# Staged prefetch of expert weights through two spare SBUF buffers with a GpSimd copy, and the activation arena re-laid to make room

A Trainium2 kernel in raw Bass, reviewed for correctness before it was run.

## The reference

~~~python
import jax, jax.numpy as jnp
from jax import lax
import numpy as np
D_MODEL = 1024
BATCH = 1
SEQ = 256
DEPTH = 1
HEAD_DIM = 64
DIL_GROUPS = ((128, 1), (512, 4), (2048, 16))
DIL_HEADS_PER_GROUP = 4
DIL_HEADS = DIL_HEADS_PER_GROUP * len(DIL_GROUPS)
DIL_OUT = DIL_HEADS_PER_GROUP * HEAD_DIM
SB_HEADS = 8
SB_OUT = SB_HEADS * HEAD_DIM
ROPE_THETA = 500000.0
ROPE_DIMS = HEAD_DIM // 4
Q_BLOCK = 128
N_EXPERTS = 32
TOP_K = 4
D_EXPERT = D_MODEL
SWIGLU_ALPHA = 1.702
SWIGLU_LIMIT = 7.0
MOE_BLOCK = 256
NORM_EPS = 1e-6
NEG_INF = -1e30
IN_COLS = 3 * DIL_HEADS * HEAD_DIM + 3 * SB_HEADS * HEAD_DIM + 2 * D_MODEL
kernel_name = "hybrid_dilated_stickbreaking_moe_layer"
def rms_norm(x, gain):
    xf = x.astype(jnp.float32)
    y = xf * lax.rsqrt(jnp.mean(xf * xf, axis=-1, keepdims=True) + NORM_EPS)
    return (y * gain.astype(jnp.float32)).astype(x.dtype)
def partial_rope(t, positions):
    half = ROPE_DIMS // 2
    inv_freq = ROPE_THETA ** (-(jnp.arange(half, dtype=jnp.float32) * 2.0 / ROPE_DIMS))
    ang = positions.astype(jnp.float32)[..., None] * inv_freq
    cos = jnp.cos(ang)[:, :, None, :]
    sin = jnp.sin(ang)[:, :, None, :]
    tr = t[..., :ROPE_DIMS].astype(jnp.float32)
    t1, t2 = tr[..., :half], tr[..., half:]
    rot = jnp.concatenate([t1 * cos - t2 * sin, t2 * cos + t1 * sin], axis=-1)
    return jnp.concatenate([rot.astype(t.dtype), t[..., ROPE_DIMS:]], axis=-1)
def dilated_group_attention(q, k, v, window, dilation):
    b, s, h, hd = q.shape
    r = dilation
    n_back = window // dilation
    length = s // r
    nb = -(-length // Q_BLOCK)
    lp = nb * Q_BLOCK
    def to_sub(t):
        t = t.reshape(b, length, r, h, hd).transpose(0, 2, 1, 3, 4)
        t = jnp.pad(t, ((0, 0), (0, 0), (0, lp - length), (0, 0), (0, 0)))
        return t.reshape(b, r, nb, Q_BLOCK, h, hd).astype(jnp.float32)
    def with_prev(t):
        prev = jnp.pad(t, ((0, 0), (0, 0), (1, 0), (0, 0), (0, 0), (0, 0)))[:, :, :-1]
        return jnp.concatenate([prev, t], axis=3)
    qs = to_sub(q)
    kc = with_prev(to_sub(k))
    vc = with_prev(to_sub(v))
    scores = jnp.einsum('brnqhd,brnkhd->brnhqk', qs, kc) * (hd ** -0.5)
    blk = jnp.arange(nb)[:, None, None]
    qi = jnp.arange(Q_BLOCK)[None, :, None] + Q_BLOCK
    ki = jnp.arange(2 * Q_BLOCK)[None, None, :]
    dist = qi - ki
    valid = (dist >= 0) & (dist <= n_back) & (blk * Q_BLOCK + ki - Q_BLOCK >= 0)
    scores = jnp.where(valid[None, None, :, None], scores, NEG_INF)
    m = jnp.max(scores, axis=-1, keepdims=True)
    p = jnp.exp(scores - m)
    den = jnp.sum(p, axis=-1)
    out = jnp.einsum('brnhqk,brnkhd->brnqhd', p, vc) / jnp.swapaxes(den, -1, -2)[..., None]
    lse = jnp.swapaxes(m[..., 0] + jnp.log(den), -1, -2)
    def from_sub(t):
        t = t.reshape((b, r, lp) + t.shape[4:])[:, :, :length]
        return jnp.swapaxes(t, 1, 2).reshape((b, s) + t.shape[3:])
    return from_sub(out), from_sub(lse)
def dilated_mixture(q, k, v):
    outs, lses = [], []
    for g, (window, dilation) in enumerate(DIL_GROUPS):
        sl = slice(g * DIL_HEADS_PER_GROUP, (g + 1) * DIL_HEADS_PER_GROUP)
        o, l = dilated_group_attention(q[:, :, sl], k[:, :, sl], v[:, :, sl], window, dilation)
        outs.append(o)
        lses.append(l)
    outs = jnp.stack(outs)
    alpha = jax.nn.softmax(jnp.stack(lses), axis=0)
    return jnp.sum(alpha[..., None] * outs, axis=0)
def stick_breaking_attention(q, k, v):
    b, s, h, hd = q.shape
    nb = s // Q_BLOCK
    qb = jnp.moveaxis(q.reshape(b, nb, Q_BLOCK, h, hd), 1, 0).astype(jnp.float32)
    kf = k.astype(jnp.float32)
    vf = v.astype(jnp.float32)
    key_idx = jnp.arange(s)
    def one_block(args):
        q_blk, i = args
        z = jnp.einsum('bqhd,bkhd->bhqk', q_blk, kf) * (hd ** -0.5)
        t = i * Q_BLOCK + jnp.arange(Q_BLOCK)
        causal = key_idx[None, :] < t[:, None]
        log_beta = jax.nn.log_sigmoid(z)
        log_not = jnp.where(causal, -jax.nn.softplus(z), 0.0)
        suffix = lax.cumsum(log_not, axis=3, reverse=True) - log_not
        weights = jnp.where(causal, jnp.exp(log_beta + suffix), 0.0)
        return jnp.einsum('bhqk,bkhd->bqhd', weights, vf)
    out = lax.map(one_block, (qb, jnp.arange(nb)))
    return jnp.moveaxis(out, 0, 1).reshape(b, s, h, hd)
def hybrid_mixer(h, positions, w_in, w_branch_a, w_branch_b, w_out):
    b, s, _ = h.shape
    widths = [DIL_HEADS * HEAD_DIM] * 3 + [SB_HEADS * HEAD_DIM] * 3 + [D_MODEL, D_MODEL]
    cuts = [int(v) for v in np.cumsum(widths)[:-1]]
    proj = h @ w_in
    qa, ka, va, qb, kb, vb, ga, gb = jnp.split(proj, cuts, axis=-1)
    qa = partial_rope(qa.reshape(b, s, DIL_HEADS, HEAD_DIM), positions)
    ka = partial_rope(ka.reshape(b, s, DIL_HEADS, HEAD_DIM), positions)
    va = va.reshape(b, s, DIL_HEADS, HEAD_DIM)
    ya = dilated_mixture(qa, ka, va).reshape(b, s, DIL_OUT).astype(h.dtype) @ w_branch_a
    yb = stick_breaking_attention(qb.reshape(b, s, SB_HEADS, HEAD_DIM),
                                  kb.reshape(b, s, SB_HEADS, HEAD_DIM),
                                  vb.reshape(b, s, SB_HEADS, HEAD_DIM)).reshape(b, s, SB_OUT).astype(h.dtype) @ w_branch_b
    merged = jax.nn.sigmoid(ga) * ya + jax.nn.sigmoid(gb) * yb
    return merged @ w_out
def clamped_swiglu(hu):
    x_glu = jnp.minimum(hu[..., ::2], SWIGLU_LIMIT)
    x_lin = jnp.clip(hu[..., 1::2], -SWIGLU_LIMIT, SWIGLU_LIMIT)
    return x_glu * jax.nn.sigmoid(SWIGLU_ALPHA * x_glu) * (x_lin + 1.0)
def moe_ffn(h, w_router, b_router, w_up, b_up, w_down, b_down):
    b, s, d = h.shape
    n_tok = b * s
    xf = h.reshape(n_tok, d)
    logits = (xf @ w_router + b_router).astype(jnp.float32)
    top_val, top_idx = lax.top_k(logits, TOP_K)
    top_w = jax.nn.softmax(top_val, axis=-1)
    n_assign = n_tok * TOP_K
    flat_e = top_idx.reshape(-1)
    flat_tok = jnp.arange(n_assign, dtype=jnp.int32) // TOP_K
    order = jnp.argsort(flat_e, stable=True)
    e_sorted = flat_e[order]
    counts = jnp.bincount(flat_e, length=N_EXPERTS)
    padded = (counts + MOE_BLOCK - 1) // MOE_BLOCK * MOE_BLOCK
    pad_end = jnp.cumsum(padded)
    pad_start = pad_end - padded
    start = jnp.cumsum(counts) - counts
    dest = pad_start[e_sorted] + jnp.arange(n_assign) - start[e_sorted]
    n_blocks = -(-n_assign // MOE_BLOCK) + N_EXPERTS
    n_slots = n_blocks * MOE_BLOCK
    tok_buf = jnp.full((n_slots,), n_tok, jnp.int32).at[dest].set(flat_tok[order])
    gate_buf = jnp.zeros((n_slots,), jnp.float32).at[dest].set(top_w.reshape(-1)[order])
    block_expert = jnp.minimum(jnp.searchsorted(pad_end, jnp.arange(n_blocks) * MOE_BLOCK, side='right'),
                               N_EXPERTS - 1)
    x_pad = jnp.concatenate([xf, jnp.zeros((1, d), xf.dtype)], axis=0)
    def expert_chunk(args):
        toks, e = args
        hu = x_pad[toks] @ w_up[e] + b_up[e]
        return clamped_swiglu(hu) @ w_down[e] + b_down[e]
    ys = lax.map(expert_chunk, (tok_buf.reshape(n_blocks, MOE_BLOCK), block_expert))
    ys = ys.reshape(n_slots, d).astype(jnp.float32) * gate_buf[:, None]
    out = jnp.zeros((n_tok + 1, d), jnp.float32).at[tok_buf].add(ys)[:n_tok]
    return out.reshape(b, s, d).astype(h.dtype)
def setup_inputs(seed: int = 0) -> dict:
    key = jax.random.key(seed)
    ks = jax.random.split(key, 24)
    def normal(k, shape, scale):
        return jax.random.normal(k, shape, jnp.float32) * scale
    L, D, E, F = DEPTH, D_MODEL, N_EXPERTS, D_EXPERT
    positions = (jnp.arange(SEQ, dtype=jnp.int32)[None, :]
                 + jax.random.randint(ks[2], (BATCH, 1), 0, 4096, dtype=jnp.int32))
    return {
        "x": normal(ks[0], (BATCH, SEQ, D), 1.0),
        "c": normal(ks[1], (BATCH, D), 1.0),
        "positions": positions,
        "ada_w": normal(ks[3], (L, D, 6 * D), D ** -0.5),
        "ada_b": normal(ks[4], (L, 6 * D), 0.01),
        "norm_mix_pre": 1.0 + normal(ks[5], (L, D), 0.05),
        "norm_mix_post": 1.0 + normal(ks[6], (L, D), 0.05),
        "norm_ffn_pre": 1.0 + normal(ks[7], (L, D), 0.05),
        "norm_ffn_post": 1.0 + normal(ks[8], (L, D), 0.05),
        "w_in": normal(ks[9], (L, D, IN_COLS), D ** -0.5),
        "w_branch_a": normal(ks[10], (L, DIL_OUT, D), DIL_OUT ** -0.5),
        "w_branch_b": normal(ks[11], (L, SB_OUT, D), SB_OUT ** -0.5),
        "w_out": normal(ks[12], (L, D, D), D ** -0.5),
        "w_router": normal(ks[13], (L, D, E), D ** -0.5),
        "b_router": normal(ks[14], (L, E), 0.01),
        "w_up": normal(ks[15], (L, E, D, 2 * F), D ** -0.5),
        "b_up": normal(ks[16], (L, E, 2 * F), 0.01),
        "w_down": normal(ks[17], (L, E, F, D), F ** -0.5),
        "b_down": normal(ks[18], (L, E, D), 0.01),
    }
def reference(x, c, positions, ada_w, ada_b, norm_mix_pre, norm_mix_post, norm_ffn_pre, norm_ffn_post,
              w_in, w_branch_a, w_branch_b, w_out, w_router, b_router, w_up, b_up, w_down, b_down):
    for layer in range(DEPTH):
        mod = (jax.nn.silu(c) @ ada_w[layer] + ada_b[layer]).astype(x.dtype)
        shift1, scale1, gate1, shift2, scale2, gate2 = jnp.split(mod[:, None, :], 6, axis=-1)
        h = rms_norm(x, norm_mix_pre[layer]) * (1.0 + scale1) + shift1
        y = hybrid_mixer(h, positions, w_in[layer], w_branch_a[layer], w_branch_b[layer], w_out[layer])
        x = (x + gate1 * rms_norm(y, norm_mix_post[layer])).astype(x.dtype)
        h = rms_norm(x, norm_ffn_pre[layer]) * (1.0 + scale2) + shift2
        y = moe_ffn(h, w_router[layer], b_router[layer], w_up[layer], b_up[layer], w_down[layer], b_down[layer])
        x = (x + gate2 * rms_norm(y, norm_ffn_post[layer])).astype(x.dtype)
    return x
_drawn_inputs = setup_inputs
def setup_inputs(seed=0):
    import zlib
    import numpy as np
    out = dict(_drawn_inputs(seed))
    spreads = {}
    factors = {'b_up': 8.0, 'b_down': 8.0}
    for name, (base, spread) in spreads.items():
        noise = np.random.default_rng([zlib.crc32(name.encode()), seed]).standard_normal(out[name].shape)
        drawn = base * np.exp(spread * noise) if base else spread * noise
        out[name] = __import__('jax').numpy.asarray(drawn.astype(out[name].dtype))
    for name, factor in factors.items():
        out[name] = (out[name] * factor).astype(out[name].dtype)
    return out
~~~

## The kernel before

This version passed the check below.

Parts that the change does not touch are left out, as marked.

~~~python
from contextlib import ExitStack
import numpy as np
import concourse.bass as bass
from concourse import mybir
ALU = mybir.AluOpType
ACT = mybir.ActivationFunctionType
F32 = mybir.dt.float32
I32 = mybir.dt.int32
AX_X = mybir.AxisListType.X
ds = bass.ds
P = 128
D = 1024
KT = D // P
T = 256
TT = T // P
HD = 64
NG, SLOTS = 3, 4
DIL_W = NG * SLOTS * HD
SB_H = 8
SB_W = SB_H * HD
QA, KA, VA = 0, DIL_W, 2 * DIL_W
QB = 3 * DIL_W
KB, VB = QB + SB_W, QB + 2 * SB_W
GA = QB + 3 * SB_W
GB = GA + D
HALF = 8
E = 32
TOPK = 4
F = 1024
FT = F // P
LIMIT, ALPHA = 7.0, 1.702
EPS = 1e-6
SCALE = HD ** -0.5
NEG = -1e30
CW = 512
DQ = D // 4
RING = 6
PASSES = [[(4, 0)], [(2, 0)], [(2, 0), (4, 64)], [(1, 0)],
          [(1, 0), (4, 128)], [(1, 0), (2, 128)], [(1, 0), (1, 128)]]
CLASS_FROM = [33, 65, 97, 129, 161, 193]
NC = len(PASSES)
QUARTERS = 4
BEHIND = (1, 2, 4, 3, 5, 6)
SPILLED = [0, 0, 0, 0, 1, 2, 4]
TURN_BANKS = [[6], [4], [4, 5], [4, 6], [4, 5, 6], [4, 5, 6], [4, 5, 6, 7]]
GATHER_BANKS = [(5, 7), (6, 7), (7, 6), (5, 7), (7, 3), (7, 3), (3, 2)]
FIRST_BANKS = (4, 5)
EXTRA_BANKS = [[], [], [], [], [4], [4], [4, 5]]
MAX_X = 2
DOWN_BANKS = [[[4]], [[5]], [[4], [5]], [[4, 6]], [[4, 5], [6]], [[4, 5], [6]], [[4, 5], [6, 7]]]
MAX_U, MAX_T, MAX_D = 8, 4, 4
TRI = 384
def up_units(k):
    out = []
    banks = [4, 5, 6, 7, 3, 2, 1, 0]
    for p, (G, _) in enumerate(PASSES[k]):
        each = 2 * F // G
        w = min(CW, each)
        for j in range(each // w):
            out.append((p, banks[len(out)], w, [g * each + j * CW for g in range(G)], j * CW // 2))
    return out
def down_tiles(k, p):
    each = KT // PASSES[k][p][0]
    return [(i % each, i // each) for i in range(FT)]
C_ID = 0
C_EPS = C_ID + P
C_SEL = C_EPS + 1
C_FREQ = C_SEL + 1
C_COLS = C_FREQ + HALF
R_ADAB, R_G = 0, 48
R_C = R_G + 4 * KT
R_N = R_C + KT
C_FIRST = C_COLS + R_N
C_ONE, C_LE, C_GE, C_ST, C_NG, C_IOTA = (C_FIRST + i * P for i in range(6))
C_MASK = C_IOTA + T
C_I32 = C_MASK + NG * P + NG * T
C_I64 = C_I32 + P
C_STACK = C_I64 + P
C_RANK = C_STACK + E
C_NUM = C_RANK + E
C_W = C_NUM + 1
LATE_W = CW + DQ + KT * E + E
# ... lines 83 to 118 left out
class Units:
# ... lines 120 to 122 left out
        self.place[name] = (bank, self.count[bank])
        self.count[bank] += 1
    def bank(self, name):
        return self.place[name][0]
    def wait_free(self, eng, name):
        b, n = self.place[name]
        if not isinstance(n, int) or n > 0:
            eng.wait_ge(self.free[b], n)
    def wait_full(self, eng, name):
        b, n = self.place[name]
        eng.wait_ge(self.full[b], n + 1)
    def wait_read(self, eng, name):
        b, n = self.place[name]
        eng.wait_ge(self.free[b], n + 1)
def layer_kernel(nc, a, out):
    ctx = ExitStack()
    with ctx:
        def sb(name, width, dt=F32, rows=P):
            return ctx.enter_context(nc.sbuf_tensor(name, [rows, width], dt))
        def sem(name):
            return ctx.enter_context(nc.semaphore(name))
        ring = sb("ring", RING * KT * CW)
        cst = sb("cst", C_W)
        x_res = sb("x_res", TT * D)
        hT = sb("hT", KT * T)
        area = sb("area", TT * D + 14848)
        yaT = sb("yaT", 2 * T)
        ybT = sb("ybT", 4 * T)
        grow = sb("grow", D)
        late = sb("late", LATE_W)
        silu_rep = sb("silu_rep", KT * 32)
        mod = sb("mod", 48)
        small = sb("small", 96)
        rope = sb("rope", 6 * TT * HALF)
        pos_i = sb("pos_i", TT, I32)
        order_i = sb("order_i", 2 * (E + 1), I32)
        xn = area[:, 0:TT * D]
        arena = area[:, TT * D:]
        cols = cst[:, C_COLS:C_COLS + R_N]
        bup, b_down_sb = late[:, 0:CW], late[:, CW:CW + DQ]
        w_router_sb, b_router_sb = late[:, CW + DQ:LATE_W - E], late[0:1, LATE_W - E:LATE_W]
        ident = cst[:, C_ID:C_ID + P]
        ones = cst[:, C_ONE:C_ONE + P]
        tri_le = cst[:, C_LE:C_LE + P]
        tri_ge = cst[:, C_GE:C_GE + P]
        iota = cst[:, C_IOTA:C_IOTA + T]
        def slot(g):
            s = g % RING
            return ring[:, s * KT * CW:(s + 1) * KT * CW]
        def chunk(g, width=CW, kt=KT):
            return slot(g)[:, 0:kt * width].rearrange("p (k n) -> p k n", k=kt)
        x3 = x_res[:, :].rearrange("p (t d) -> p t d", t=TT)
        kept = xn[:, :].rearrange("p (b n) -> p b n", n=CW)
        xn3 = xn[:, :].rearrange("p (t d) -> p t d", t=TT)
        hT3 = hT[:, :].rearrange("p (k t) -> p k t", k=KT)
        def region(at, shape):
            n = int(np.prod(shape))
            v = arena[:, at:at + n]
            if len(shape) == 2:
                v = v.rearrange("p (x y) -> p x y", x=shape[0])
            elif len(shape) == 3:
                v = v.rearrange("p (x y z) -> p x y z", x=shape[0], y=shape[1])
            return v
        qk = region(0, (TT, 2 * DIL_W))
        vtok = region(3072, (TT, DIL_W + SB_W))
        qkT = region(5632, (12, T))
        sbT = region(8704, (8, T))
        gates = region(10752, (16, T))
        sbw = region(10752, (10, TRI))
        prob = xn[:, 0:NG * P + NG * T]
        def sb_weight(h):
            if h % 4 < 2:
                return sbw[:, 4 + h % 4, :]
            return xn[:, NG * TRI + h % 2 * TRI:NG * TRI + (h % 2 + 1) * TRI]
        def qk_blocks(u):
            return (4 * (u % 3) + u // 3, 4 * (u % 3) + u // 3 + 2)
        probT = region(8704, (NG, TRI))
        probT2 = region(2048, (2, TRI))
        def dil_weight(i, g):
            if i % 2 == 0:
                return probT[:, g, :]
            return probT2[:, g, :] if g < 2 else xn[:, NG * TRI:NG * TRI + TRI]
        merged = region(5632, (KT, T))
        brw = region(7680, (4, T))
        XT = region(2048, (KT, T))
        hid = region(4096, (2, F))
        hidT = region(6144, (2, F))
        Y = hid
        S = region(10240, (TT, T))
        Sg = region(10752, (2, TT * P))
        GT = region(11264, (2, T))
        xw = region(11776, (8, T))
        pick = yaT[:, :].rearrange("p (c m) -> p c m", c=4)
        lg = region(13824, (8, TT * E))
        posm = region(14336, (TT, E + 1))
        gate = region(14336 + 2 * (E + 1), (TT, E + 1))
        top = region(14336 + 4 * (E + 1), (TT, 8))
        posm2 = region(14336 + 4 * (E + 1) + 16, (TT, E + 1))
        posm64 = region(0, (TT, E + 1))
        gT = region(14592, (T,))
        gate4 = region(11776, (TT, P))
        lpT = region(10240, (T,))
        ada_sums = [grow[:, 0:CW], grow[:, CW:D]] + [region(i * CW, (CW,)) for i in (0, 1, 2, 3, 8, 9)]
        row2 = region(4096, (D,))
        gain1 = region(2048, (D,))
        gain2 = region(9216, (D,))
        junk = arena[:, 8192:8192 + D]
        last_junk = (junk, gain2)
        shift_rep = hT[:, 0:KT * P].rearrange("p (k t) -> p k t", k=KT)
        lbias = lg[:, 5, E:2 * E]
        psum = ctx.enter_context(nc.psum_tensor("psum", [P, 8 * 512], F32))
        ps = [psum[:, b * 512:(b + 1) * 512] for b in range(8)]
        acc4 = psum[:, 0:4 * 512].rearrange("p (c t n) -> p c t n", c=4, t=TT)
        bank_full = [sem(f"bank_full{b}") for b in range(8)]
        bank_free = [sem(f"bank_free{b}") for b in range(8)]
        slot_full = [sem(f"slot_full{s}") for s in range(RING)]
        ld_cst, ld_pos, ld_small = map(sem, ("ld_cst", "ld_pos", "ld_small"))
        ld_x = [sem(f"ld_x{tt}") for tt in range(TT)]
        xn_ready, ec_ready, silu_ready, ang_ready, rope_ready = map(sem, (
            "xn_ready", "ec_ready", "silu_ready", "ang_ready", "rope_ready"))
        rot_done, pick_ready, sb_na, sb_e, sb_ln = map(sem, (
            "rot_done", "pick_ready", "sb_na", "sb_e", "sb_ln"))
        sb_sp, sb_l, sb_w, dl_max, dl_exp = map(sem, (
            "sb_sp", "sb_l", "sb_w", "dl_max", "dl_exp"))
        dl_p, sig_ready, merged_ready, x1_ready = map(sem, (
            "dl_p", "sig_ready", "merged_ready", "x1_ready"))
        lmod_ready, sel_ready, lexp_ready, lmax_ready, gate_ready = map(sem, (
            "lmod_ready", "sel_ready", "lexp_ready", "lmax_ready", "gate_ready"))
        cls_ready, s_ready, g_ready, sg_ready = map(sem, (
            "cls_ready", "s_ready", "g_ready", "sg_ready"))
        place_ready, order_ready, first_slots = sem("place_ready"), sem("order_ready"), sem("first_slots")
        gates_wide = sem("gates_wide")
        m_ready, act_ready, acc_done, out_ready, stored = map(sem, (
            "m_ready", "act_ready", "acc_done", "out_ready", "stored"))
        rms_ready, sq_ready = map(sem, (
            "rms_ready", "sq_ready"))
        up_full, dn_full, dn_read, ht_full, ht_read, gt_full, gt_read, xg_full, xg_read = map(sem, (
            "up_full", "dn_full", "dn_read", "ht_full", "ht_read", "gt_full", "gt_read",
            "xg_full", "xg_read"))
        ada_sum, sum_zero, ld_bias = map(sem, ("ada_sum", "sum_zero", "ld_bias"))
        ld_gain = [sem("ld_gain1"), sem("ld_gain2")]
        up_pair = [sem(f"up_pair{i}") for i in range(KT // 2)]
        dn_half = [sem(f"dn_half{i}") for i in range(2)]
        up_used, dn_used = sem("up_used"), sem("dn_used")
        xe_full, xe_read = sem("xe_full"), sem("xe_read")
        spilled, restored = sem("spilled"), sem("restored")
        chain = sem("chain")
        sbq_part = [sem(f"sbq_part{q}") for q in range(QUARTERS - 1)]
        weighed = sem("weighed")
        front = []
        where = {}
        def add_chunk(name, src, kt=KT, width=CW):
            where[name] = len(front)
            front.append((src.rearrange("p (k n) -> p k n", k=kt), kt, width))
        def add_ada(m):
            add_chunk(f"ada{m}", a["ada_w"][m - 4])
        def add_in(name, c0):
            add_chunk(name, a["w_in"][c0 // CW if c0 <= VA else 4 + (c0 - QB) // CW])
        add_chunk("adaq0", a["ada_quarters"][0])
        add_in("sbq", QB)
        for q in range(1, QUARTERS):
            add_chunk(f"adaq{q}", a["ada_quarters"][q])
        for name, c0 in (("sbk", KB), ("sbv", VB)):
            add_in(name, c0)
        for m in range(3):
            if m < 2:
                add_ada(4 + m)
            add_in(f"qk{m}", m * CW)
        add_in("va0", VA)
        add_chunk("va1", a["w_in_va1"], KT, DIL_W - CW)
        for m in range(4):
            add_in(f"gate{m}", GA + m * CW)
            add_ada(6 + m)
        add_chunk("wa", a["w_branch_a"], 2, D)
# ... lines 297 to 301 left out
        NF = len(front)
        un = Units(bank_full, bank_free)
        for q in range(QUARTERS):
            un.add(f"hT{q}", 2 + q)
            un.add(f"ar{q}", 6)
            un.add(f"ada_a{q}", 7)
        for i, n in enumerate(("sbq0", "sbq1", "sbk0", "sbk1", "sbv0", "sbv1", "qk00", "qk01", "qk10", "qk11", "qk20",
                               "qk21", "va00", "va01", "va1")):
            un.add(n, i % 2 + (2 if n.startswith("sbk") else 0))
        un.add("g0", 0)
        for h in range(SB_H):
# ... lines 313 to 359 left out
        def up_weights(kk):
            return slot(NF + kk // 2)[:, kk % 2 * 2 * F:(kk % 2 + 1) * 2 * F]
        def down_weights(kk):
            return slot(NF + 4 + kk // 4)[:, kk % 4 * D:(kk % 4 + 1) * D]
        def expert_at(eng, e):
            return eng.value_load(order_i[0:1, ds(e, 1)], min_val=0, max_val=E - 1)
        def class_at(eng, e):
            return eng.value_load(order_i[0:1, ds(E + 1 + e, 1)], min_val=0, max_val=NC - 1)
        def by_class(eng, cls, body, tag, root, again=None):
            only = [eng.engine]
            nc.br_cmp(cls, 0, f"{tag}_near", f"{tag}_rare1", "IS_EQ", engines=only)
            for k in range(1, NC):
                nc.switch_bb(f"{tag}_rare{k}", parent=root)
                if k < NC - 1:
                    nc.br_cmp(cls, k, f"{tag}_far{k}", f"{tag}_rare{k + 1}", "IS_EQ", engines=only)
                else:
                    nc.br(f"{tag}_far{k}", engines=only)
            with nc.body(f"{tag}_near", parent=root, valid_engines=only):
                body(0)
                nc.br(f"{tag}_done", engines=only)
            nc.switch_bb(f"{tag}_done", parent=root)
            def others():
                for k in BEHIND:
                    with nc.body(f"{tag}_far{k}", parent=root, valid_engines=only):
                        body(k)
                        if again:
                            again(f"{tag}_over{k}")
                        else:
                            nc.br(f"{tag}_done", engines=only)
                    if again:
# ... lines 390 to 393 left out
        def experts(eng, tag, one):
# ... lines 395 to 397 left out
            nc.br(f"{tag}_loop", engines=only)
            with nc.body(f"{tag}_loop", valid_engines=only) as root:
                def again(over):
                    nc.regs_add(i, i, 1)
# ... lines 402 to 409 left out
            nc.switch_bb(f"{tag}_end")
        block = ctx.enter_context(nc.Block())
        @block.sync
        def _(sp):
            sp.dma_start(cst[:, 0:C_FIRST], a["cst"][:, 0:C_FIRST]).then_inc(ld_cst, 16)
            sp.dma_start(x3[:, 1, :], a["x"][0][P:T, :]).then_inc(ld_x[1], 16)
            def sbq_load(q):
                g = where["sbq"]
                done = sbq_part[q] if q < QUARTERS - 1 else slot_full[g % RING]
                ks = slice(2 * q, 2 * q + 2)
                sp.dma_start(chunk(g)[:, ks, :], front[g][0][:, ks, :]).then_inc(done, 16)
            for g, (src, kt, width) in enumerate(front):
                if names[g] == "sbq":
                    continue
                if g >= RING:
                    sp.wait_ge(*released[names[g - RING]])
                sp.dma_start(chunk(g, width, kt), src).then_inc(slot_full[g % RING], 16)
                for q in range(QUARTERS):
                    if names[g] == f"adaq{q}":
                        sbq_load(q)
            def up_load(e, j):
                src = a["w_up"][ds(e, 1), j, :, :]
                sp.dma_start(slot(NF + j), src.rearrange("e p n -> p (e n)")).then_inc(up_pair[j], 16)
            def down_load(e, j):
                src = a["w_down"][ds(e, 1), j, :, :]
                sp.dma_start(slot(NF + 4 + j), src.rearrange("e p n -> p (e n)")).then_inc(dn_half[j], 16)
            for j in range(KT // 2):
                sp.wait_ge(*released[names[NF + j - RING]])
                up_load(0, j)
            for j in range(2):
                sp.wait_ge(*released[names[NF + 4 + j - RING]])
                down_load(0, j)
            sp.wait_ge(order_ready, 1)
            with sp.Fori(1, E) as e:
                number = expert_at(sp, e)
                for j in range(KT // 2):
                    if j < KT // 2 - 1:
                        sp.wait_ge(up_used, (KT - 2) * e - (KT - 2) + 2 * j + 2)
                    else:
                        sp.wait_ge(up_full, MAX_U * e)
                    up_load(number, j)
                for j in range(2):
                    if j == 0:
                        sp.wait_ge(dn_used, (FT // 2 - 1) * e - (FT // 2 - 1) + 2)
                    else:
                        sp.wait_ge(dn_full, MAX_D * e)
                    down_load(number, j)
            for tt in range(TT):
                sp.wait_ge(out_ready, 2 * (tt + 1))
                sp.dma_start(out[0, tt * P:(tt + 1) * P, :], xn3[:, tt, :]).then_inc(stored, 16)
            sp.wait_ge(stored, 16 * TT)
        @block.tensor
        def _(pe):
            def arrived(name):
                g = where[name]
                pe.wait_ge(slot_full[g % RING], 16 * (g // RING + 1))
                return g
            def fill(name, steps):
                un.wait_free(pe, name)
                for s in steps:
                    ins = pe.matmul(s[0], s[1], s[2], start=s[3], stop=s[4], skip_group_check=True)
                ins.then_inc(bank_full[un.bank(name)], 1)
            def turn(name, pairs):
                un.wait_free(pe, name)
                for o, i_, idn in pairs:
                    ins = pe.transpose(o, i_, idn)
                ins.then_inc(bank_full[un.bank(name)], 1)
            def bank(name):
                return ps[un.bank(name)]
            def tok_unit(name, w, tt, width=CW, col=0, last=True, first=True):
                o = bank(name)[:, col:col + width]
                return [(o, hT3[:, k, tt * P:(tt + 1) * P], w[:, k, 0:width], k == 0, k == KT - 1) for k in range(KT)]
            def chan_unit(name, w, m0):
                r = []
                for m in range(2):
                    c0 = (m0 + m) * P
# ... lines 486 to 488 left out
            def ada_rows(q):
                w = chunk(arrived(f"adaq{q}"))
                fill(f"ar{q}", [(bank(f"ar{q}")[32 * (k % 4):32 * (k % 4) + 32, :], silu_rep[:, k * 32:(k + 1) * 32],
                                 w[:, k, :], k < 4, k >= 4) for k in range(KT)])
            def ada_columns(q):
# ... lines 494 to 500 left out
            def turn_x(q):
                turn(f"hT{q}", [(bank(f"hT{q}")[:, i * T + tt * P:i * T + (tt + 1) * P],
                                 xn3[:, tt, (2 * q + i) * P:(2 * q + i + 1) * P], ident)
                                for i in range(2) for tt in range(TT)])
# ... lines 505 to 515 left out
            def sbq_quarter(m, q):
                if q == 0:
                    un.wait_free(pe, f"sbq{m}")
                for i in range(2):
                    for k in (2 * q, 2 * q + 1):
                        o, l, r, _, last = steps[m][KT * i + k]
                        ins = pe.matmul(o, l, r, start=i == 0 and k == 0, stop=last, skip_group_check=True)
                if q == QUARTERS - 1:
                    ins.then_inc(bank_full[un.bank(f"sbq{m}")], 1)
            for q in range(QUARTERS):
                if q < QUARTERS - 1:
                    ada_rows(q + 1)
                    pe.wait_ge(sbq_part[q], 16)
                else:
                    arrived("sbq")
                un.wait_read(pe, f"hT{q}")
                sbq_quarter(0, q)
                if q < QUARTERS - 1:
# ... lines 534 to 754 left out
            def body(e, k):
# ... lines 756 to 774 left out
                def up_bias(u):
                    p, b, w, firsts, _ = units[u]
                    G, _ = passes[p]
# ... lines 778 to 797 left out
                for kk in range(last):
                    if kk % 2 == 0:
                        pe.wait_ge(up_pair[kk // 2], 16 * e + 16)
                    for u in range(n_u) if kk % 2 == 0 else reversed(range(n_u)):
                        ins = up_step(u, kk)
                    if kk == KT - 1:
                        ins.then_inc(up_full, 1)
                    elif kk < KT - 2:
                        ins.then_inc(up_used, 1)
                if last < KT:
                    pe.wait_ge(up_pair[KT // 2 - 1], 16 * e + 16)
                    for u in range(n_u):
                        for kk in range(last, KT):
                            ins = up_step(u, kk)
                        ins.then_inc(up_full, 1)
                def turn_four(i):
                    at = 0
# ... lines 815 to 851 left out
                for kk in range(FT):
                    if kk % 4 == 0:
                        pe.wait_ge(dn_half[kk // 4], 16 * e + 16)
                    for p in range(len(passes)) if kk % 2 else reversed(range(len(passes))):
                        G, _ = passes[p]
                        M, W = P // G, D // G
                        q, of = down_tiles(k, p)[kk]
                        for d, b in enumerate(DOWN_BANKS[k][p]):
# ... lines 860 to 865 left out
                            if kk == FT - 1:
                                ins.then_inc(dn_full, 1)
                    if kk % 2 and kk < FT - 1:
                        ins.then_inc(dn_used, 1)
                pe.wait_ge(dn_read, MAX_D * e + MAX_D)
                if two:
                    pe.wait_ge(restored, e + 1)
# ... lines 873 to 884 left out
        def _(act):
# ... lines 886 to 899 left out
            act.wait_ge(ang_ready, 1)
            act.activation(rope[:, 4 * 16:6 * 16], rope[:, 2 * 16:4 * 16], ACT.Sin).then_inc(rope_ready, 1)
            def copy_out(name, dst, src=None):
                un.wait_full(act, name)
# ... lines 904 to 922 left out
            def sb_exp(h):
                act.wait_ge(sb_na, h + 1)
                act.activation(sbw[:, 2 + h % 2, :], sbw[:, h % 2, :], ACT.Exp).then_inc(sb_e, 1)
                act.wait_ge(sb_e, h + 1)
                act.activation(sbw[:, h % 2, :], sbw[:, 2 + h % 2, :], ACT.Ln, bias=1.0).then_inc(sb_ln, 1)
            def sb_weights(h):
                act.wait_ge(sb_l, h + 1)
                act.activation(sb_weight(h), sbw[:, 8 + h % 2, :], ACT.Exp).then_inc(sb_w, 1)
            def sb_copy(p):
                copy_out(f"sbo{p}", ybT[:, p * T:(p + 1) * T], ps[un.bank(f"sbo{p}")][:, 0:T])
# ... lines 933 to 1005 left out
            ins.then_inc(gates_wide, 1)
            def modulated(k, to, of):
                return act.activation(XT[:, k, to], of, ACT.Identity, scale=small[:, 72 + k:73 + k],
                                      bias=mod[:, 24 + k:25 + k])
# ... lines 1010 to 1023 left out
            def body(e, k):
# ... lines 1025 to 1042 left out
                for u, (_, _, w, _, _) in enumerate(units):
                    act.wait_ge(g_ready, MAX_U * e + MAX_U - n_u + u + 1)
                    act.activation(xw[:, 4 + u % 2, 0:w // 2], xw[:, u % 2, 0:w // 2], ACT.Sigmoid,
                                   scale=ALPHA).then_inc(sg_ready, 1)
# ... lines 1047 to 1075 left out
        def _(v):
# ... lines 1077 to 1131 left out
            for q in range(QUARTERS):
# ... lines 1133 to 1138 left out
                link(v.scalar_tensor_tensor(out=small[:, 64 + lo:66 + lo], in0=mod[:, KT + lo:KT + lo + 2], scalar=1.0,
                                            in1=cols[:, R_G + lo:R_G + lo + 2], op0=ALU.add, op1=ALU.mult))
                un.wait_full(v, f"hT{q}")
                for i in range(2):
                    k = lo + i
                    ins = v.tensor_scalar(hT3[:, k, :], ps[un.bank(f"hT{q}")][:, i * T:(i + 1) * T],
                                          small[:, 64 + k:65 + k], mod[:, k:k + 1], ALU.mult, ALU.add)
                ins.then_inc(bank_free[un.bank(f"hT{q}")], 1)
            def blocks(ap):
                return ap[:, 0:P], ap[:, T:TRI]
            def sum_step(m, k, first):
                g = where[f"ada{m}"]
                w, to = chunk(g), ada_sums[m - 4]
# ... lines 1152 to 1180 left out
            def sb_third(h):
                un.wait_full(v, f"c{h}")
                L = sbw[:, 8 + h % 2, :]
# ... lines 1184 to 1205 left out
            for tt in range(TT):
                q4 = qk[:, tt, :].rearrange("p (h d) -> p h d", h=nh)
                t1, t2 = q4[:, :, 0:HALF], q4[:, :, HALF:2 * HALF]
                sin = rope[:, 4 * n + tt * HALF:4 * n + (tt + 1) * HALF]
                cos = rope[:, 5 * n + tt * HALF:5 * n + (tt + 1) * HALF]
                sin = sin.rearrange("p (o d) -> p o d", o=1).broadcast_to([P, nh, HALF])
                cos = cos.rearrange("p (o d) -> p o d", o=1).broadcast_to([P, nh, HALF])
# ... lines 1213 to 1218 left out
                link(v.tensor_tensor(t2, w[2], w[3], ALU.add))
            v.sem_inc(rot_done, 1)
            for i in range(SLOTS):
                if i > 0:
# ... lines 1223 to 1225 left out
                un.wait_full(v, f"s{i}0")
                ins = v.tensor_tensor_reduce(out=prob[:, 0:TRI], in0=ps[2][:, 0:TRI], in1=cst[:, c:c + TRI],
                                             scale=1.0, scalar=-3e38, op0=ALU.add, op1=ALU.max,
                                             accum_out=small[:, 24:25])
                ins.then_inc(bank_free[2], 1)
                un.wait_full(v, f"s{i}1")
                ins = v.tensor_tensor_reduce(out=prob[:, TRI:TRI + 2 * T], in0=ps[3][:, :],
                                             in1=cst[:, c + TRI:c + TRI + 2 * T], scale=1.0, scalar=-3e38,
                                             op0=ALU.add, op1=ALU.max, accum_out=small[:, 30:31])
                ins.then_inc(bank_free[3], 1)
                un.wait_read(v, f"s{i}1")
                un.wait_full(v, f"s{i}2")
                ins = v.tensor_tensor_reduce(out=prob[:, TRI + 2 * T:TRI + 3 * T], in0=ps[4][:, 0:T],
                                             in1=cst[:, c + TRI + 2 * T:c + TRI + 3 * T], scale=1.0,
                                             scalar=small[:, 30:31], op0=ALU.add, op1=ALU.max,
                                             accum_out=small[:, 25:26])
# ... lines 1242 to 1244 left out
                link(v.tensor_scalar(small[:, 26:28], small[:, 24:26], -SCALE, None, ALU.mult))
                v.sem_inc(dl_max, 1)
                v.wait_ge(dl_exp, 2 * (i + 1))
                link(v.reciprocal(small[:, 22:24], small[:, 28:30]))
                v.tensor_scalar(prob[:, 0:TRI], prob[:, 0:TRI], small[:, 22:23], None, ALU.mult)
                link(v.tensor_scalar(prob[:, TRI:], prob[:, TRI:], small[:, 23:24], None, ALU.mult))
                v.sem_inc(dl_p, 1)
                if i == 0:
                    un.wait_full(v, "qkT5")
# ... lines 1254 to 1261 left out
            for m in range(KT):
                un.wait_full(v, f"br{m}")
                b = ps[un.bank(f"br{m}")]
                v.tensor_tensor(brw[:, 2 * (m % 2), :], b[:, 0:T], gates[:, m, :], ALU.mult)
                ins = v.tensor_tensor(brw[:, 2 * (m % 2) + 1, :], b[:, T:2 * T], gates[:, KT + m, :], ALU.mult)
                ins.then_inc(bank_free[un.bank(f"br{m}")], 1)
                un.wait_read(v, f"br{m}")
                ins = v.tensor_tensor(merged[:, m, :], brw[:, 2 * (m % 2), :], brw[:, 2 * (m % 2) + 1, :], ALU.add)
            link(ins)
            v.sem_inc(merged_ready, 1)
            un.wait_full(v, "dlo1")
            v.memset(row2, 0.0).then_inc(sum_zero, 1)
            def gate_rows():
                v.wait_ge(ld_gain[0], 16)
                for dh, unit in enumerate(("grow1a", "grow1b")):
                    un.wait_full(v, unit)
                    ins = v.tensor_tensor(grow[:, dh * CW:(dh + 1) * CW], ps[un.bank(unit)],
                                          gain1[:, dh * CW:(dh + 1) * CW], ALU.mult)
                    ins.then_inc(bank_free[un.bank(unit)], 1)
                un.wait_read(v, "grow1a")
                un.wait_read(v, "grow1b")
            gate_rows()
            def logit_scale():
                un.wait_full(v, "lbias")
                v.tensor_copy(lbias, ps[un.bank("lbias")][:, 0:E]).then_inc(bank_free[un.bank("lbias")], 1)
                un.wait_read(v, "lbias")
                wr = w_router_sb[:, :].rearrange("p (k n) -> p k n", k=KT)
                v.tensor_tensor(wr, wr, small[:, 72:80].rearrange("p (k n) -> p k n", n=1).broadcast_to([P, KT, E]),
                                ALU.mult).then_inc(lmod_ready, 1)
            logit_scale()
            link(v.memset(arena[:, 14336:14336 + 4 * (E + 1)], 0.0))
            link(v.memset(posm2, 0.0))
            link(v.memset(posm64, 0.0))
            v.wait_ge(ld_bias, 32)
            for k in range(KT):
                sum_step(10, k, False)
            def x1_turned(tt, dh):
                n = f"x1T{tt}{dh}"
                un.wait_full(v, n)
                v.tensor_copy(hT3[:, 4 * dh:4 * dh + 4, tt * P:(tt + 1) * P],
                              ps[un.bank(n)][:, :].rearrange("p (k t) -> p k t", k=4)).then_inc(bank_free[un.bank(n)], 1)
            def logit_out(tt):
                n = f"logit{tt}"
                un.wait_full(v, n)
                ins = v.scalar_tensor_tensor(out=lg[:, 0, tt * E:(tt + 1) * E], in0=ps[un.bank(n)][:, 0:E],
                                             scalar=small[:, 42 + tt:43 + tt], in1=lbias, op0=ALU.mult, op1=ALU.add)
                ins.then_inc(bank_free[un.bank(n)], 1)
                un.wait_read(v, n)
            logit, expl, sel, rest = lg[:, 0, :], lg[:, 1, :], lg[:, 2, :], lg[:, 3, :]
            def chosen(tt):
                of = logit[:, tt * E:(tt + 1) * E]
                link(v.max(top[:, tt, :], of))
                link(v.tensor_scalar(small[:, 50 + tt:51 + tt], top[:, tt, 0:1], -1.0, None, ALU.mult))
                v.sem_inc(lmax_ready, 1)
                link(v.memset(top[:, tt, TOPK:8], 3e38))
                link(v.match_replace(out=rest[:, tt * E:(tt + 1) * E], in_to_replace=top[:, tt, :], in_values=of,
                                     imm_value=-3e38))
            for tt in range(TT):
# ... lines 1320 to 1350 left out
            link(v.tensor_tensor(sel, rest, logit, ALU.not_equal))
            v.sem_inc(sel_ready, 1)
            v.wait_ge(lexp_ready, 2)
            link(v.tensor_tensor(expl, expl, sel, ALU.mult))
# ... lines 1355 to 1357 left out
            for tt in range(TT):
                ins = v.tensor_tensor(lg[:, 4, tt * E:(tt + 1) * E], ps[1][:, tt * E:(tt + 1) * E],
                                      sel[:, tt * E:(tt + 1) * E], ALU.mult)
            ins = v.tensor_copy(lg[:, 5, 0:E], ps[1][:, 2 * E:3 * E])
            ins.then_inc(bank_free[1], 1)
            un.wait_read(v, "rank")
            for tt in range(TT):
                ins = v.tensor_scalar(posm[:, tt, 0:E], lg[:, 4, tt * E:(tt + 1) * E], -1.0, None, ALU.add)
            link(ins)
            def slots_of(e):
                for tt in range(TT):
                    ins = v.tensor_scalar(S[:, tt, :], iota, posm[:, tt, ds(e, 1)], small[:, 42 + tt:43 + tt],
                                          ALU.is_equal, ALU.mult)
                return ins
# ... lines 1372 to 1379 left out
            for least in CLASS_FROM:
                link(v.scalar_tensor_tensor(out=lg[:, 6, 0:E], in0=lg[:, 5, 0:E], scalar=least - 0.5,
                                            in1=lg[:, 6, 0:E], op0=ALU.is_ge, op1=ALU.add))
            v.tensor_copy(order_i[0:1, E + 1:E + 2], lg[0:1, 6, 0:1]).then_inc(cls_ready, 1)
            def gates_of(e, k):
                for p, (G, t0) in enumerate(PASSES[k]):
# ... lines 1386 to 1420 left out
            def body(e, k):
# ... lines 1422 to 1429 left out
                def clamped(u):
                    _, b, w, _, _ = units[u]
                    if u >= 2:
                        v.wait_ge(act_ready, base + u - 1)
                    v.wait_ge(up_full, base + u + 1)
                    two_ = ps[b][:, 0:w].rearrange("p (n two) -> p two n", two=2)
                    v.tensor_scalar(xw[:, u % 2, 0:w // 2], two_[:, 0, :], LIMIT, None, ALU.min).then_inc(g_ready, 1)
                    v.tensor_scalar(xw[:, 2 + u % 2, 0:w // 2], two_[:, 1, :], LIMIT, -LIMIT, ALU.min,
                                    ALU.max)
                def finish(u):
# ... lines 1440 to 1445 left out
                    v.scalar_tensor_tensor(out=hid[:, p, to:to + h], in0=xw[:, 2 + u % 2, 0:h], scalar=1.0,
                                           in1=xw[:, 6 + u % 2, 0:h], op0=ALU.add, op1=ALU.mult).then_inc(act_ready, 1)
                for u in range(n_u + 1):
                    if u < n_u:
# ... lines 1450 to 1468 left out
                for p, (G, _) in enumerate(passes):
                    w = min(D // G, CW)
                    for d, b in enumerate(DOWN_BANKS[k][p]):
                        v.wait_ge(dn_full, MAX_D * e + MAX_D - n_d + at + 1)
                        v.tensor_copy(Y[:, p, d * w:(d + 1) * w], ps[b][:, 0:w]).then_inc(dn_read, 1)
                        at += 1
# ... lines 1475 to 1507 left out
_OUT = (1, T, D)
# ... lines 1509 to 1546 left out
def kernel(**inputs):
# ... lines 1548 to 1551 left out
    for name, value in laid_out(inputs).items():
        v = np.ascontiguousarray(value)
        arrays[f"in_{name}"] = v
        a[name] = nc.dram_tensor(f"in_{name}", v.shape, mybir.dt.from_np(v.dtype), kind="ExternalInput").ap()
    out = nc.dram_tensor("out_0", _OUT, F32, kind="ExternalOutput").ap()
# ... lines 1557 to 1560 left out
~~~

## The change

The change fetches some weights of experts 1, 2, 7 and 8 before their ring slots are free. SP loads them into two 16 KiB-per-partition staging buffers, and GpSimd copies them into the ring once the tensor engine has finished with the previous expert's weights. To find the space, `hT`, `ybT` and `silu_rep` move into one larger `area`, and all data that lives through the expert loop moves out of the staging ranges. The semaphore totals that the tensor engine waits for stay as they were, because each GpSimd copy adds 16 to `up_pair` or `dn_half` as a DMA would.

~~~diff
--- before.py
+++ after.py
@@ -34,8 +34,10 @@
 NEG = -1e30
 CW = 512
 DQ = D // 4
 RING = 6
+UP_BY_WAY = {1: 0, 2: 2, 7: 3, 8: 5}
+DOWN_BY_WAY = {1: 1, 7: 4}
 PASSES = [[(4, 0)], [(2, 0)], [(2, 0), (4, 64)], [(1, 0)],
           [(1, 0), (4, 128)], [(1, 0), (2, 128)], [(1, 0), (1, 128)]]
 CLASS_FROM = [33, 65, 97, 129, 161, 193]
 NC = len(PASSES)
@@ -143,22 +145,22 @@
             return ctx.enter_context(nc.semaphore(name))
         ring = sb("ring", RING * KT * CW)
         cst = sb("cst", C_W)
         x_res = sb("x_res", TT * D)
-        hT = sb("hT", KT * T)
-        area = sb("area", TT * D + 14848)
+        area = sb("area", TT * D + KT * T + 14848 + 2048)
         yaT = sb("yaT", 2 * T)
-        ybT = sb("ybT", 4 * T)
         grow = sb("grow", D)
         late = sb("late", LATE_W)
-        silu_rep = sb("silu_rep", KT * 32)
         mod = sb("mod", 48)
         small = sb("small", 96)
         rope = sb("rope", 6 * TT * HALF)
         pos_i = sb("pos_i", TT, I32)
         order_i = sb("order_i", 2 * (E + 1), I32)
         xn = area[:, 0:TT * D]
-        arena = area[:, TT * D:]
+        hT = area[:, TT * D:TT * D + KT * T]
+        arena = area[:, TT * D + KT * T:]
+        ybT, silu_rep = arena[:, 10752:10752 + 4 * T], arena[:, 11776:11776 + KT * 32]
+        extra = [area[:, TT * D:TT * D + KT * CW], arena[:, 8192:8192 + KT * CW]]
         cols = cst[:, C_COLS:C_COLS + R_N]
         bup, b_down_sb = late[:, 0:CW], late[:, CW:CW + DQ]
         w_router_sb, b_router_sb = late[:, CW + DQ:LATE_W - E], late[0:1, LATE_W - E:LATE_W]
         ident = cst[:, C_ID:C_ID + P]
@@ -186,10 +188,10 @@
         qk = region(0, (TT, 2 * DIL_W))
         vtok = region(3072, (TT, DIL_W + SB_W))
         qkT = region(5632, (12, T))
         sbT = region(8704, (8, T))
-        gates = region(10752, (16, T))
-        sbw = region(10752, (10, TRI))
+        gates = region(12288, (16, T))
+        sbw = region(12288, (10, TRI))
         prob = xn[:, 0:NG * P + NG * T]
         def sb_weight(h):
             if h % 4 < 2:
                 return sbw[:, 4 + h % 4, :]
@@ -207,22 +209,21 @@
         XT = region(2048, (KT, T))
         hid = region(4096, (2, F))
         hidT = region(6144, (2, F))
         Y = hid
-        S = region(10240, (TT, T))
-        Sg = region(10752, (2, TT * P))
-        GT = region(11264, (2, T))
-        xw = region(11776, (8, T))
+        S = region(16384, (TT, T))
+        Sg = region(12288, (2, TT * P))
+        GT = region(12800, (2, T))
+        xw = region(13312, (8, T))
         pick = yaT[:, :].rearrange("p (c m) -> p c m", c=4)
-        lg = region(13824, (8, TT * E))
-        posm = region(14336, (TT, E + 1))
-        gate = region(14336 + 2 * (E + 1), (TT, E + 1))
-        top = region(14336 + 4 * (E + 1), (TT, 8))
-        posm2 = region(14336 + 4 * (E + 1) + 16, (TT, E + 1))
-        posm64 = region(0, (TT, E + 1))
-        gT = region(14592, (T,))
-        gate4 = region(11776, (TT, P))
-        lpT = region(10240, (T,))
+        lg = region(15360, (8, TT * E))
+        posm = region(15872, (TT, E + 1))
+        gate = region(15872 + 2 * (E + 1), (TT, E + 1))
+        top = region(15872 + 4 * (E + 1), (TT, 8))
+        posm2 = region(15872 + 4 * (E + 1) + 16, (TT, E + 1))
+        posm64 = rope[:, 0:TT * (E + 1)].rearrange("p (x y) -> p x y", x=TT)
+        gT = region(16128, (T,))
+        gate4 = region(13312, (TT, P))
         ada_sums = [grow[:, 0:CW], grow[:, CW:D]] + [region(i * CW, (CW,)) for i in (0, 1, 2, 3, 8, 9)]
         row2 = region(4096, (D,))
         gain1 = region(2048, (D,))
         gain2 = region(9216, (D,))
@@ -263,8 +264,9 @@
         ld_gain = [sem("ld_gain1"), sem("ld_gain2")]
         up_pair = [sem(f"up_pair{i}") for i in range(KT // 2)]
         dn_half = [sem(f"dn_half{i}") for i in range(2)]
         up_used, dn_used = sem("up_used"), sem("dn_used")
+        extra_full, extra_read = ([sem(f"{n}{j}") for j in range(2)] for n in ("extra_full", "extra_read"))
         xe_full, xe_read = sem("xe_full"), sem("xe_read")
         spilled, restored = sem("spilled"), sem("restored")
         chain = sem("chain")
         sbq_part = [sem(f"sbq_part{q}") for q in range(QUARTERS - 1)]
@@ -439,26 +441,83 @@
             for j in range(2):
                 sp.wait_ge(*released[names[NF + 4 + j - RING]])
                 down_load(0, j)
             sp.wait_ge(order_ready, 1)
-            with sp.Fori(1, E) as e:
-                number = expert_at(sp, e)
-                for j in range(KT // 2):
-                    if j < KT // 2 - 1:
-                        sp.wait_ge(up_used, (KT - 2) * e - (KT - 2) + 2 * j + 2)
-                    else:
-                        sp.wait_ge(up_full, MAX_U * e)
-                    up_load(number, j)
+            un.wait_full(sp, "logit1")
+            def up_by_way(number, e):
                 for j in range(2):
-                    if j == 0:
-                        sp.wait_ge(dn_used, (FT // 2 - 1) * e - (FT // 2 - 1) + 2)
-                    else:
-                        sp.wait_ge(dn_full, MAX_D * e)
-                    down_load(number, j)
+                    if UP_BY_WAY[e]:
+                        sp.wait_ge(extra_read[j], UP_BY_WAY[e])
+                    sp.dma_start(extra[j], a["w_up"][ds(number, 1), j, :, :].rearrange("e p n -> p (e n)")
+                                 ).then_inc(extra_full[j], 16)
+            def up_rest(number, e):
+                sp.wait_ge(up_used, (KT - 2) * e)
+                up_load(number, 2)
+                sp.wait_ge(up_full, MAX_U * e)
+                up_load(number, 3)
+            def down_by_way(number, e):
+                for j in range(2):
+                    sp.wait_ge(extra_read[j], DOWN_BY_WAY[e])
+                    sp.dma_start(extra[j], a["w_down"][ds(number, 1), j, :, :].rearrange("e p n -> p (e n)")
+                                 ).then_inc(extra_full[j], 16)
+            def down_direct(number, e):
+                sp.wait_ge(dn_used, (FT // 2 - 1) * e - (FT // 2 - 1) + 2)
+                down_load(number, 0)
+                sp.wait_ge(dn_full, MAX_D * e)
+                down_load(number, 1)
+            def direct(first, last):
+                with sp.Fori(first, last) as e:
+                    number = expert_at(sp, e)
+                    for j in range(KT // 2):
+                        if j < KT // 2 - 1:
+                            sp.wait_ge(up_used, (KT - 2) * e - (KT - 2) + 2 * j + 2)
+                        else:
+                            sp.wait_ge(up_full, MAX_U * e)
+                        up_load(number, j)
+                    down_direct(number, e)
+            def two_by_way(first):
+                with sp.Fori(first, first + 1) as e:
+                    number = expert_at(sp, e)
+                    up_by_way(number, first)
+                    down_by_way(number, first)
+                    up_rest(number, first)
+                with sp.Fori(first + 1, first + 2) as e:
+                    number = expert_at(sp, e)
+                    up_by_way(number, first + 1)
+                    up_rest(number, first + 1)
+                    down_direct(number, first + 1)
+            two_by_way(1)
+            direct(3, 7)
+            two_by_way(7)
+            direct(9, E)
             for tt in range(TT):
                 sp.wait_ge(out_ready, 2 * (tt + 1))
                 sp.dma_start(out[0, tt * P:(tt + 1) * P, :], xn3[:, tt, :]).then_inc(stored, 16)
             sp.wait_ge(stored, 16 * TT)
+        @block.gpsimd
+        def _(gp):
+            def moved(j, to, landed):
+                for c in range(KT):
+                    ins = gp.tensor_copy(to[:, c * CW:(c + 1) * CW], extra[j][:, c * CW:(c + 1) * CW])
+                ins.then_inc(landed, 16)
+            for e in sorted(UP_BY_WAY):
+                for j in range(2):
+                    gp.wait_ge(extra_full[j], 16 * (UP_BY_WAY[e] + 1))
+                    gp.wait_ge(up_used, (KT - 2) * (e - 1) + 2 * j + 2)
+                    moved(j, slot(NF + j), up_pair[j])
+                    gp.wait_ge(up_pair[j], 16 * e + 16)
+                    gp.sem_inc(extra_read[j], 1)
+                if e not in DOWN_BY_WAY:
+                    continue
+                for j in range(2):
+                    gp.wait_ge(extra_full[j], 16 * (DOWN_BY_WAY[e] + 1))
+                    if j == 0:
+                        gp.wait_ge(dn_used, (FT // 2 - 1) * (e - 1) + 2)
+                    else:
+                        gp.wait_ge(dn_full, MAX_D * e)
+                    moved(j, slot(NF + 4 + j), dn_half[j])
+                    gp.wait_ge(dn_half[j], 16 * e + 16)
+                    gp.sem_inc(extra_read[j], 1)
         @block.tensor
         def _(pe):
             def arrived(name):
                 g = where[name]
@@ -1288,9 +1347,9 @@
                 wr = w_router_sb[:, :].rearrange("p (k n) -> p k n", k=KT)
                 v.tensor_tensor(wr, wr, small[:, 72:80].rearrange("p (k n) -> p k n", n=1).broadcast_to([P, KT, E]),
                                 ALU.mult).then_inc(lmod_ready, 1)
             logit_scale()
-            link(v.memset(arena[:, 14336:14336 + 4 * (E + 1)], 0.0))
+            link(v.memset(arena[:, 15872:15872 + 4 * (E + 1)], 0.0))
             link(v.memset(posm2, 0.0))
             link(v.memset(posm64, 0.0))
             v.wait_ge(ld_bias, 32)
             for k in range(KT):
~~~

## The check

The check is the build for the chip, then a run in the instruction-level simulator with its race detector on. The run must end, and the outputs must be finite and agree with the reference within bounds. The ways it can end:

A. it passes
B. a data race: two accesses to the same memory (SBUF, PSUM or DRAM) that nothing orders, a PSUM bank conflict among them
C. a semaphore race: a wait that different increments can meet, or an increment or clear that is not ordered with a wait and can change what the wait sees
D. deadlock or hang: instructions wait on each other for ever, whether the build finds the cycle, the simulator stops, or the run times out
E. NaN or inf turns up in an output or on the way
F. wrong values: finite, but they differ from the reference by more than the check allows
G. a read of memory that was never written or still holds another tile's data, or an access out of bounds
H. the build refuses the kernel: no space, an operand or instruction that the hardware rules do not allow, or a check of the builder such as low-precision accumulation
I. the chip stops the program with an error

## The review, before the run

**Space.** The merge adds 768 floats per partition. The listed tensors come to 53,111 floats, or 212,444 bytes. The Trainium skill's SBUF page gives about 208 KiB usable, so only a few hundred bytes remain before padding. This is tight but fits.

**Layout.** `extra[0]` is `hT` plus arena 0–2048, and `extra[1]` is arena 8192–12288.
- During the loop XT, hid and hidT fill 2048–8192.
- Sg, GT, xw, lg, posm and gT fill 12288–16384. Each moved by +1536 together with `gates` and `sbw`, so their mutual overlaps are unchanged.
- S takes 16384–16896, which is exactly the arena's end. The visible posm memset moved with posm.
- `posm64` leaves arena 0 for `rope[:, 0:66]`. Rope's last readers are the vector engine's rotation ops, long before the memset.
- `ybT` (10752–11776) and `silu_rep` (11776–12032) lie between `sbT` and `gates` and overlap no other mixer region.

**First staging load.** SP waits for `order_ready` and for `logit1` full. The logits are the last visible use of `hT`. `junk` serves the norms whose rstd feeds `logit_out`, so it is finished by then. At the end, `last_junk` is written only after all experts, hence after the last staging copy.

**Least trusted place.** `gain2` (arena 9216–10240) lies inside `extra[1]`. The load is safe only if the vector engine multiplies by `gain2` before it raises `order_ready`. That code is not shown. `row2` shares space with `hid`, so the broadcast must precede the first expert. `last_junk` also treats `gain2` as dead later. An early read is likely but not proved.

**Staging counts.** The loads per buffer run up1, down1, up2, up7, down7, up8, numbered 0–5. These match `UP_BY_WAY` and `DOWN_BY_WAY`. SP waits `extra_read` ≥ 1, 2, 3, 4, 5 before loads 1–5, and GpSimd waits `extra_full` ≥ 16(n+1). At most one DMA per buffer is in flight.

**Ring slots.**
- GpSimd waits `up_used` ≥ 6(e-1)+2j+2, `dn_used` ≥ 3(e-1)+2 and `dn_full` ≥ 4e, the same thresholds as the old SP loads.
- `up_rest` waits `up_used` ≥ 6e for pair 2 and `up_full` ≥ 8e for pair 3, as before.
- The next direct load into a slot, for example e=3 pair 0 at `up_used` ≥ 14, follows expert 2's use. That use followed the wait on the copy.

**Mixed increments.** `up_pair[0]` rises 16 (DMA), 32 and 48 (GpSimd), then 64 (DMA). Each step is ordered after the one before through PE, so no wait has two candidate sets of increments. GpSimd waits for its own `up_pair` or `dn_half` total before `sem_inc(extra_read)`, so that increment cannot overtake the copy.

**Only the last of eight copies signals.** Each Q7 core runs its instructions in order on its own partitions, according to the skill's GPSIMD page. Completion of the last copy on all cores therefore covers the first seven. A checker stricter about Pool, or a builder refusing a compute increment of 16, is a residual risk.

**Deadlock.** In `two_by_way(1)` SP blocks on `extra_read` ≥ 1, which needs only expert 0's `up_used` ≥ 2 and 4. It then issues pairs 2 and 3 of expert 1 before asking for `extra_read` ≥ 2, which needs expert 0's downs. Expert 0 was fully loaded earlier. For e=7, everything expert 6 needs is already issued. The trips 1, 2, 3–6, 7, 8 and 9–31 cover every expert once.

**Shapes and values.** Both staged sources are 4096 floats per partition, and eight 512-wide copies cover a slot. The fp32 copies keep the values unchanged. `lpT` is removed and no shown line uses it.

Chances: A 68, B 13, C 4, D 3, E 1, F 2, G 1, H 7, I 1.

Forecast: A.

## The result

The version passed the check. It also gave the right result on a Trainium2 chip.

## Which parts matter

Each of these was run through the same check:

- the change without its part at lines 443 to 456 (from `with sp.Fori(1, E) as e:`) of the kernel before: deadlocked ("DeadlockException: Deadlock detected! / simulate(): machine quiescent with 5 timeline(s) still parked — deadlock: /   core 0 I-196: parked on SemWait { wait: SyncWait { sync_type: semaphore, id: 188, ant_name: Some("extra_full0"), wait_mode: sem_ge_imm, wait_value: Some(16), wait_reg: None }, receive_overhead_ns: 8 }")
- the change without its part at lines 461 to 1292 (from `@block.tensor`) of the kernel before: deadlocked ("DeadlockException: Deadlock detected! / simulate(): machine quiescent with 45 timeline(s) still parked — deadlock: /   core 0 I-1431: parked on DeviceAcquire { device: Engine { engine: PE, component: WAIT_STAGE }, role: OTHER, parts: DeviceParts { mask: 65535, mode: 0 } }")

## Why

The version passed the check and gave the right result on a Trainium2 chip. Two partial versions deadlocked. They show that the SP producer and the GpSimd consumer must come together.

**Producer and consumer of `extra_full`.** In code order SP comes first. Its new `up_by_way` and `down_by_way` load `extra[j]` and raise `extra_full[j]` by 16. The GpSimd block follows and waits `gp.wait_ge(extra_full[j], 16 * (UP_BY_WAY[e] + 1))`. At e=1, j=0 that value is 16. With SP's old loop restored, nothing raises `extra_full0`. The run stopped with a wait parked on `extra_full0` at 16, which is this first wait.

**The other direction.** With the part at lines 461 to 1292 left out, the GpSimd block is gone and the memset stays at its old address. SP, earlier in the code, then waits in `down_by_way`, at expert 1, for `extra_read[0]` ≥ 1. PE, later in the code, needs `up_pair[0]` ≥ 32 for expert 1. The missing GpSimd block alone raises `extra_read`, and it alone fills expert 1's pair 0; SP's later direct loads of that pair lie behind SP's own stuck wait. The tool names a PE wait-stage acquisition and 45 parked timelines. That fits, though it does not name the semaphore. The memset was not left out alone, so its own effect was not run.

**Staging buffers.** Loads on each buffer run up1, down1, up2, up7, down7, up8, numbered 0 to 5 by the two tables. SP waits for `extra_read[j]` to reach the load's number before it overwrites the buffer. GpSimd raises `extra_read[j]` only after its wait on its own `up_pair` or `dn_half` total, so the copy has finished. Without that wait the next DMA could overwrite bytes still being copied (not run).

**Ring slots.** Before copying expert e, GpSimd waits `up_used` ≥ 6(e-1)+2j+2 for the two up pairs. For the down halves it waits `dn_used` ≥ 3(e-1)+2 and `dn_full` ≥ 4e. These are the old SP thresholds for reuse. PE raises `up_used` six times and `dn_used` three times per expert. At e=3 SP's direct load of pair 0 waits for 14, which PE reaches only after reading expert 2's copied pair.

**Mixed increments on one semaphore.** `up_pair[0]` goes 16 by DMA, 32 and 48 by GpSimd, then 64 by DMA. Each later step is issued only after PE has used the data of the one before, so no wait can be met by a different mix.

**No cycle.** SP issues pairs 2 and 3 of expert 1 in `up_rest` before it waits for `extra_read` ≥ 2. That value needs expert 0's down work, whose weights were loaded before the loop. The same order holds at expert 7, with expert 6 fully issued.

**Space and layout.** `extra[0]` covers `hT` and arena 0–2048, and `extra[1]` covers arena 8192–12288. Loop data sits at 2048–8192 and 12288–16896. `posm64` moved to `rope`, and `S` to 16384. Leaving either at its old place would have put it inside a staging buffer (not run). The listed tensors come to 212,444 bytes per partition.

**First load against older tenants.** SP issues it after `sp.wait_ge(order_ready, 1)` and `un.wait_full(sp, "logit1")`. Earlier tenants include `ada_sums` for `ada6` to `ada9` at arena 0–2048, `shift_rep` in `hT`, and `gain2` at 9216–10240. The pass shows no race there in the simulated run, but the lines ordering `gain2` are not printed.

Which row classes the run sent through the staged experts is not shown, and neither is whether the prefetch saves time.

## On a chip

The right result was also obtained on a Trainium2 chip, so little is left open on values for that input. The Trainium skill's page on the GPSIMD engine says consecutive Pool instructions are not a barrier between its cores; to know that the eight copies of a slot are done, the code relies on each core's own order and on a semaphore wait after the last copy. How often that timing was exercised on the chip is not shown.

## The review in hindsight

The forecast was right. The deciding steps were the numbering of the six loads per buffer against `extra_read` and `extra_full`, and the deadlock trace through `up_rest`. The two deadlocked partial versions bear out that the handshake needs both sides.

There is a real gap. The layout section walks `hT`, `posm64`, `ybT` and `silu_rep`, but never mentions that `ada_sums` places the partial sums of `ada6` to `ada9` at arena 0–2048, or that `shift_rep` lives in `hT`. Both lie in `extra[0]`. The phrase "The logits are the last visible use of `hT`" speaks of `hT` alone, the lower half of `extra[0]`; arena 0–2048 is the upper half. The definition `region(i * CW, (CW,)) for i in (0, 1, 2, 3, 8, 9)` shows the overlap. `logit_scale` copies `lbias` and raises `lmod_ready` before the logits, which points to these tenants being dead by then.

The doubt about `gain2` was fair: the lines that order it are left out, and the passing run, not the printed code, answers it. The caution about an increment of 16 from a compute instruction was likewise answered by the run: the build and the simulator took it.

## What to carry to other kernels

When a prefetch goes through a staging buffer, number the loads on each buffer and check that the full and read semaphores count the same sequence. Leaving out either the loading side or the copying side deadlocked here. When a copy replaces a DMA as the writer of a slot, keep the old reuse thresholds and the old increment per fill, and wait for the copy's own completion before handing the buffer back. List every older tenant of memory that a staging buffer covers, and find the wait that ends each one.
